# A change to a kernel

A Trainium2 kernel in raw Bass. Each change is traced through the code before it is run; then its result is given, and at the end why.

## The inputs

From the reference program:

~~~python
D_MODEL = 1024
BATCH = 1
SEQ = 512
DEPTH = 1
HEAD_DIM = 64
SB_WIDTH = D_MODEL // 2
N_HEADS_SB = SB_WIDTH // HEAD_DIM
DSA_WIDTH = D_MODEL // 2
N_HEADS_DSA = DSA_WIDTH // HEAD_DIM
KV_DIM = HEAD_DIM
IDX_HEADS = 8
IDX_DIM = 64
INDEX_TOPK_MAX = 256
BLOCK_Q = 128
REL_BUCKETS = 32
REL_MAX_DIST = 128
N_EXPERTS = 16
N_GROUPS = 4
EXPERTS_PER_GROUP = N_EXPERTS // N_GROUPS
TOP_K = 2
D_EXPERT = D_MODEL // 2
N_MOD = 6
EPS = 1e-6
IN_SIZES = [SB_WIDTH, SB_WIDTH, SB_WIDTH,
            DSA_WIDTH, KV_DIM, KV_DIM,
            IDX_HEADS * IDX_DIM, IDX_DIM, IDX_HEADS,
            D_MODEL, D_MODEL]
N_IN = int(sum(IN_SIZES))
IN_OFFSETS = [int(o) for o in np.cumsum(IN_SIZES)[:-1]]
kernel_name = "hybrid_stickbreak_dsa_grouped_moe_adaln"
_drawn_inputs = setup_inputs
def setup_inputs(seed: int = 0) -> dict:
    key = jax.random.key(seed)
    ks = jax.random.split(key, 20)
    f32 = jnp.float32
    nrm = lambda k, shape, s: jax.random.normal(k, shape, f32) * s
    return {
        "x": nrm(ks[0], (BATCH, SEQ, D_MODEL), 1.0),
        "c": nrm(ks[1], (BATCH, D_MODEL), 1.0),
        "w_ada": nrm(ks[2], (DEPTH, D_MODEL, N_MOD * D_MODEL), 0.5 * D_MODEL ** -0.5),
        "b_ada": nrm(ks[3], (DEPTH, N_MOD * D_MODEL), 0.02),
        "norm1_g": 1.0 + nrm(ks[4], (DEPTH, D_MODEL), 0.02),
        "w_in": nrm(ks[5], (DEPTH, D_MODEL, N_IN), D_MODEL ** -0.5),
        "q_norm_g": 1.0 + nrm(ks[6], (DEPTH, HEAD_DIM), 0.02),
        "k_norm_g": 1.0 + nrm(ks[7], (DEPTH, KV_DIM), 0.02),
        "rel_bias": nrm(ks[8], (REL_BUCKETS, N_HEADS_DSA), 0.5),
        "w_o_a": nrm(ks[9], (DEPTH, SB_WIDTH, D_MODEL), SB_WIDTH ** -0.5),
        "w_o_b": nrm(ks[10], (DEPTH, DSA_WIDTH, D_MODEL), DSA_WIDTH ** -0.5),
        "w_out": nrm(ks[11], (DEPTH, D_MODEL, D_MODEL), D_MODEL ** -0.5),
        "norm2_g": 1.0 + nrm(ks[12], (DEPTH, D_MODEL), 0.02),
        "router_w": nrm(ks[13], (D_MODEL, N_EXPERTS), D_MODEL ** -0.5),
        "router_b": nrm(ks[14], (N_EXPERTS,), 0.01),
        "w_gate": nrm(ks[15], (DEPTH, N_EXPERTS, D_MODEL, D_EXPERT), D_MODEL ** -0.5),
        "w_up": nrm(ks[16], (DEPTH, N_EXPERTS, D_MODEL, D_EXPERT), D_MODEL ** -0.5),
        "w_down": nrm(ks[17], (DEPTH, N_EXPERTS, D_EXPERT, D_MODEL), D_EXPERT ** -0.5),
    }
def setup_inputs(seed=0):
    import zlib
    import numpy as np
    out = dict(_drawn_inputs(seed))
    spreads = {}
    factors = {'norm1_g': 5.329,
     'q_norm_g': 8.0,
     'k_norm_g': 8.0,
     'rel_bias': 3.441,
     'norm2_g': 3.106,
     'router_b': 3.045}
    for name, (base, spread) in spreads.items():
        noise = np.random.default_rng([zlib.crc32(name.encode()), seed]).standard_normal(out[name].shape)
        drawn = base * np.exp(spread * noise) if base else spread * noise
        out[name] = __import__('jax').numpy.asarray(drawn.astype(out[name].dtype))
    for name, factor in factors.items():
        out[name] = (out[name] * factor).astype(out[name].dtype)
    return out
~~~

## The kernel

This version passes the check below. Parts that the changes do not touch are left out, as marked.

~~~python
from contextlib import ExitStack
import numpy as np
import concourse.bass as bass
from concourse import mybir
F32 = mybir.dt.float32
F32R = mybir.dt.float32r
BF16 = mybir.dt.bfloat16
I32 = mybir.dt.int32
ALU = mybir.AluOpType
ACT = mybir.ActivationFunctionType
AX = mybir.AxisListType
P = 128
D = 1024
S = 512
KD = D // P
NT = S // P
DH = 64
HEADS = 8
# ... lines 19 to 27 left out
BIAS_LEN = 640
# ... lines 29 to 39 left out
KVW = 2 * DH + HEADS
C_GB = C_GA + D
RAW = 4
SPL = 3
CH = 2048
# ... lines 45 to 55 left out
def hybrid_layer(nc, x, c, w_ada, b_ada, norm1_g, w_in, q_norm_g, k_norm_g, rel_bias, w_o_a, w_o_b,
# ... lines 57 to 60 left out
    def at(name, shape, dt, kb):
        assert BASE + kb * 1024 + int(np.prod(shape[1:])) * (2 if dt == BF16 else 4) <= 229368
        return nc.alloc_sbuf_tensor_at(name, [P] + shape, dt, offset=BASE + int(kb * 1024))
    raw = [at(f"raw{i}", [CH], F32, 8 * i) for i in range(RAW)]
    w_hi = [at(f"w_hi{i}", [CH], F32R, 32 + 16 * i) for i in range(SPL)]
    w_lo = [at(f"w_lo{i}", [CH], F32R, 40 + 16 * i) for i in range(SPL)]
    act_hi = at("act_hi", [KD, S], F32R, 80)
    act_lo = at("act_lo", [KD, S], F32R, 96)
# ... lines 69 to 72 left out
    xres = at("xres", [NT, D], F32, 112)
# ... lines 74 to 81 left out
    oaT = [at("oaT_hi", [4, S], F32R, 128), at("oaT_lo", [4, S], F32R, 136)]
    obT = [at("obT_hi", [4, S], F32R, 152), at("obT_lo", [4, S], F32R, 144)]
    va = at("va", [NT, HW], F32, 160)
    kiT = at("kiT", [S], F32, 168)
    kbT = at("kbT", [S], F32, 170)
    vb = at("vb", [NT, P], F32, 172)
    oh_sb = at("oh_sb", [BIAS_LEN], F32, 128)
# ... lines 89 to 99 stand in the diff
    ab = [at(f"ab{i}", [2, S - P * i], F32, 187 + (0, 4, 7, 9)[i]) for i in range(NT)]
    rel = at("relu_tmp", [2, S], F32, 197)
    lrow = [at(f"lrow{i}", [2, S], F32, 182 + 4 * i) for i in range(2)]
    pT = [at("pT0", [NT, S], F32, 190), at("pT1", [NT, S], F32, 160)]
    etmp = [at(f"etmp{i}", [S], F32, 198 + 2 * i) for i in range(2)]
    gate1 = at("gate1", [D], F32, 168)
    junk = at("junk", [D], F32, 128)
# ... lines 107 to 135 left out
    def tiny(name, shape, dt=F32):
        kb = small[0]
        n = int(np.prod(shape)) * (2 if dt == BF16 else 4)
        small[0] = kb + (n + 31) // 32 * 32 / 1024
        return at(name, shape, dt, kb)
    ident = tiny("ident", [P])
    ones = tiny("ones", [P])
    negones = tiny("negones", [P])
    negtri = tiny("negtri", [P])
    before = tiny("before", [P])
    identb = tiny("identb", [P], BF16)
    neg_ge = tiny("neg_ge", [P], BF16)
    neg_gt = tiny("neg_gt", [P], BF16)
# ... lines 149 to 154 stand in the diff
    epsc = tiny("epsc", [1])
    wi = tiny("wi", [NT, HEADS])
    st = tiny("st", [NT, 10])
    m8 = [tiny(f"m8_{i}", [8]) for i in range(2)]
    nmax = tiny("nmax", [4])
    rsum = tiny("rsum", [4])
    over_f = tiny("over_f", [1])
# ... lines 162 to 166 left out
    with ExitStack() as ctx:
        psum = ctx.enter_context(nc.psum_tensor("ps", [P, 8, 512], F32))
        ps = [psum[:, i, :] for i in range(8)]
        zt = [psum[:, 0:2, :], psum[:, 2:4, :]]
        sd = psum[:, 5:7, :]
        def sem(name):
            return ctx.enter_context(nc.semaphore(name))
        wk = w_in[0].rearrange("(c k p) n -> c p k n", k=4, p=P)
        def cols(buf, n0, n1, nk=4):
            return buf[:, :].rearrange("p (k n) -> p k n", k=nk)[:, :, n0:n1]
        chunks = []
        def add_w(name, pieces, nk=4):
            chunks.append((name, nk, pieces))
        def add_in(name, col):
            for h in range(2):
                add_w(name, [(0, 512, wk[h][:, :, col:col + 512])])
# ... lines 183 to 189 stand in the diff
                           (KVW, KVW + DH, wk[h][:, :, C_KI:C_KI + DH]),
                           (KVW + DH, KVW + 2 * DH, wk[h][:, :, C_KI:C_KI + DH])])
        add_in("qb", C_QB)
        add_in("qa", C_QA)
# ... lines 194 to 202 stand in the diff
        wk8 = w_in[0].rearrange("(k p) n -> p k n", p=P)
        for g in range(8):
            add_w(f"g{g}", [(0, 256, wk8[:, :, C_GA + 256 * g:C_GA + 256 * g + 256])], 8)
        oak = w_o_a[0].rearrange("(k p) n -> p k n", p=P)
        obk = w_o_b[0].rearrange("(k p) n -> p k n", p=P)
        for half in range(2):
            add_w(f"oa{half}", [(0, 512, oak[:, :, 512 * half:512 * half + 512])])
            add_w(f"ob{half}", [(0, 512, obk[:, :, 512 * half:512 * half + 512])])
        wo = w_out[0].rearrange("(c k p) n -> c p k n", k=4, p=P)
        for half in range(2):
            for h in range(2):
                add_w(f"wo{half}", [(0, 512, wo[h][:, :, 512 * half:512 * half + 512])])
        N_RAW = len(chunks)
        first = {}
        for n, ch in enumerate(chunks):
# ... lines 218 to 224 stand in the diff
        raw_slot = [n % RAW if n < N_PROJ else (n - N_PROJ) % 2 for n in range(N_RAW)]
        spl_slot = [w % SPL if w < W_PROJ else (w - W_PROJ) % 2 for w in range(N_W)]
        raw_prev = [max([m for m in range(n) if raw_slot[m] == raw_slot[n]], default=None) for n in range(N_RAW)]
        spl_prev = [max([v for v in range(w) if spl_slot[v] == spl_slot[w]], default=None) for w in range(N_W)]
        slot_count, fill = [0] * RAW, []
        for n, ch in enumerate(chunks):
            slot_count[raw_slot[n]] += 16 * len(ch[2])
            fill.append(slot_count[raw_slot[n]])
        raw_in = [sem(f"raw_in{i}") for i in range(RAW)]
# ... lines 234 to 240 stand in the diff
        gate_ps, gate_sb, gate_sig = sem("gates_ps"), sem("gates_sb"), sem("gates_sig")
        st_bias, st_mod, st_out = sem("st_bias"), sem("st_mod"), sem("st_out")
        const_ready = sem("const_ready")
        pool_chain = sem("pool_chain")
        dve_chain = sem("dve_chain")
        act_chain = sem("act_chain")
        sc_ready = sem("sc_ready")
# ... lines 248 to 254 stand in the diff
        oa_ps, oa_hi, oa_sp = sem("oa_ps"), sem("oa_hi"), sem("oa_sp")
        side_ps, side_sb = sem("side_ps"), sem("side_sb")
        score_ok, score_cut = sem("score_ok"), sem("score_cut")
        mask_ready = sem("mask_ready")
        l_ps, l_sb, p_exp, p_norm, pT_ps, pT_sb = (
            sem(n) for n in ("l_ps", "l_sb", "p_exp", "p_norm", "pT_ps", "pT_sb"))
        ob_ps, ob_hi, ob_sp = sem("ob_ps"), sem("ob_hi"), sem("ob_sp")
        merged_ok, m_hi, m_sp = sem("merged_ok"), sem("m_hi"), sem("m_sp")
        x1_ready, h2_ss, h2_sd, h2_rows, h2_hiR, h2_sp = (
            sem(n) for n in ("x1_ready", "h2_ss", "h2_sd", "h2_rows", "h2_hi_ready", "h2_split"))
        h2T_ps, h2T_sb, r_ps, r_exp, r_sel, pos_ps, route_ok = (
            sem(n) for n in ("h2T_ps", "h2T_sb", "router_ps", "router_exp", "route_sel", "pos_ps", "route_ok"))
        r_lg = sem("router_logits")
        sel_ready, hg_ps, hg_hi, hg_sp, g_ps, u_ps, silu_ok, hid_ok, hidT_ps, hidT_h, hidT_sp = (
            sem(n) for n in ("sel_ready", "hg_ps", "hg_hi", "hg_split", "gate_ps", "up_ps", "silu_ok", "hid_ok",
                             "hidT_ps", "hidT_hi", "hidT_split"))
        st_x1, idx_ok, y_sb, scat = sem("st_x1"), sem("slot_index"), sem("y_scaled"), sem("scattered")
# ... lines 272 to 278 stand in the diff
        SEGS += [("wo0", 0, False), ("wo1", 1, False)]
        seg_at = {name: n for n, (name, _, _) in enumerate(SEGS)}
        def seg_done(name, m):
            return 4 * seg_at[name] + m + 1
        def half_before(name):
            half = SEGS[seg_at[name]][1]
            return 4 * sum(1 for _, h, _ in SEGS[:seg_at[name]] if h == half)
        def bank(name, m):
            return ps[4 * SEGS[seg_at[name]][1] + m]
# ... lines 288 to 298 stand in the diff
                used.append((w_used, n_used))
        HP = HEADS // 2
        STEPS = [(hp, i) for hp in range(HP) for i in range(NT - 1, -1, -1)]
        def sp_tile(hp, i):
            return sp_late[i - 2][hp % 2] if i >= 2 else sp_soon[i]
        side_a = [[] for _ in STEPS]
# ... lines 305 to 316 left out
        def _(sp):
            sp.dma_start(c_col[:, :], c[0].rearrange("(k p) -> p k", p=P),
                         allow_slow_non_contiguous=True).then_inc(ld_c, 16)
            def load(n):
                if raw_prev[n] is not None:
                    sp.wait_ge(chunk_split, raw_prev[n] + 1)
                name, nk, pieces = chunks[n]
# ... lines 324 to 334 stand in the diff
            dv = w_down[0].rearrange("e (c k p) d -> e c p k d", k=2, p=P)
            def load_e(z, r, src, nk, e, h):
                sp.dma_start(e_raw[r][:, :].rearrange("p (k n) -> p k n", k=nk),
                             src[bass.ds(e, 1), h].rearrange("a p k n -> (a p) k n")).then_inc(e_in[r], 16)
            def stage_loads(X, e, z0, first_):
                for cc in range(4 if first_ else 6):
                    r = (z0 + cc) % E_RAW
                    z = EC * X + cc - (0 if first_ else 2)
                    if not first_ or not isinstance(X, int):
                        sp.wait_ge(e_split, z - E_RAW + 1) if not isinstance(z, int) or z >= E_RAW else None
                    if isinstance(z, int) and z < E_RAW:
                        if z < 2:
                            sp.wait_ge(m_sp, KD)
                        elif z == 2:
                            sp.wait_ge(seg_ready, seg_done("oa1", 3))
                        elif z < 5:
                            sp.wait_ge(chunk_split, N_RAW - 5 + z + 1)
                        else:
                            sp.wait_ge(r_ps, NT)
# ... lines 354 to 357 left out
            def pass_loads(X0):
# ... lines 359 to 363 left out
                for h in range(2):
                    z = EC * (X0 + N_EXP) - 2 + h
                    sp.wait_ge(e_split, z - E_RAW + 1)
                    load_e(z, (4 + h) % E_RAW, dv, 2, N_EXP - 1, h)
            pass_loads(0)
            sp.wait_ge(route_ok, 1)
# ... lines 370 to 375 left out
        def _(pool):
            n_chain = [0]
            def link(ins):
                n_chain[0] += 1
                ins.then_inc(pool_chain, 1)
                pool.wait_ge(pool_chain, n_chain[0])
            def tri(t, fill, op, base, cm, step):
# ... lines 383 to 389 stand in the diff
            tri(ident, 1.0, ALU.not_equal, 0, 1, -1)
            link(pool.memset(identb[:, :], 0.0))
            tri(identb, 1.0, ALU.not_equal, 0, 1, -1)
            link(pool.memset(ones[:, :], 1.0))
            link(pool.memset(negones[:, :], -1.0))
            link(pool.memset(negtri[:, :], -1.0))
# ... lines 396 to 407 left out
            pool.dma_start(qkg[:, 0:DH], q_norm_g.partition_broadcast(P).rearrange("p a d -> p (a d)")).then_inc(ld_small, 16)
            pool.dma_start(qkg[:, DH:2 * DH], k_norm_g.partition_broadcast(P).rearrange("p a d -> p (a d)")).then_inc(ld_small, 16)
            pool.dma_start(rw[:, :, :], router_w.rearrange("(k p) e -> p k e", p=P)).then_inc(ld_small, 16)
            pool.dma_start(rb[:, :], router_b.partition_broadcast(P)).then_inc(ld_small, 16)
            pool.wait_ge(bias_sb, 1)
            pool.dma_start(bias_d, bv_sb[0:HEADS, :]).then_inc(st_bias, 16)
            def toep_load(half, signal):
# ... lines 415 to 423 stand in the diff
                    pool.wait_ge(evac[0], half_before("ada1") + 4)
                    pool.dma_start(mod_d[0], modrow[0:1, :]).then_inc(st_mod, 16)
            pool.wait_ge(evac[1], half_before("ada2") + 4)
            pool.dma_start(mod_d[1], modrow[0:1, :]).then_inc(st_mod, 16)
            for i in range(1, NT):
                pool.wait_ge(score_ok, HEADS * i)
# ... lines 430 to 440 left out
            pool.dma_start(xres[:, :, :], x[0].rearrange("(t p) d -> p t d", p=P)).then_inc(ld_x2, 16)
            pool.dma_start(gate1[:, :], mod_d[0][:, 0:D].partition_broadcast(P).rearrange("p a d -> p (a d)")).then_inc(ld_g1, 16)
            pool.wait_ge(seg_ready, seg_done("ob1", 3))
            for dst, src in ((shift2, mod_d[0][:, D:2 * D]), (amp2, mod_d[1][:, 0:D]), (g2row, norm2_g)):
                pool.dma_start(dst[:, :], src.partition_broadcast(P).rearrange("p a d -> p (a d)")).then_inc(ld_r2, 16)
            ov = out[0].rearrange("(t p) d -> p t d", p=P)
            for tt in range(NT):
                pool.wait_ge(x1_ready, NT + tt + 1)
                pool.dma_start(ov[:, tt], xres[:, tt]).then_inc(st_x1, 16)
            pool.wait_ge(h2_sp, NT)
            pool.wait_ge(h2T_ps, 2 * NT)
            pool.dma_start(gate2[:, :], mod_d[1][:, D:2 * D].partition_broadcast(P).rearrange("p a d -> p (a d)")).then_inc(ld_g2, 16)
            pool.wait_ge(st_x1, 16 * NT)
            def scatter(X):
# ... lines 455 to 457 left out
                pool.indirect_dma_start(out[0], bass.IndirectOffsetOnAxis(slot_tok[:, X % 2:X % 2 + 1], 0),
                                        ys[X % 2][:, :], None, compute_op=ALU.add).then_inc(scat, 16)
# ... lines 460 to 469 left out
        def _(pe):
            def split_ready(n):
                pe.wait_ge(chunk_split, n + 1)
            def three(o, a, b, start, stop):
                pe.matmul(o, a[0], b[1], start=start, stop=False)
                pe.matmul(o, a[1], b[0], start=False, stop=False)
                return pe.matmul(o, a[0], b[0], start=False, stop=stop)
            def wpart(w, k, n0, n1):
                s_ = spl_slot[w]
                return (w_hi[s_][:, 512 * k + n0:512 * k + n1], w_lo[s_][:, 512 * k + n0:512 * k + n1])
            def seg(name, X, between=None):
                stationary = SEGS[seg_at[name]][2]
                if half_before(name):
                    pe.wait_ge(evac[SEGS[seg_at[name]][1]], half_before(name))
                raws = first[name]
                for ci, n in enumerate(raws):
                    split_ready(n)
                    if ci and between:
                        between()
                    for m in range(4):
                        for k in range(4):
                            kk = 4 * ci + k
                            go, end = ci == 0 and k == 0, ci == len(raws) - 1 and k == 3
                            xs = slice(0, S) if stationary else slice(P * m, P * m + P)
                            xx = tuple(part[:, kk, xs] for part in X)
                            if stationary:
                                last = three(bank(name, m)[:, :], wpart(w_of[n], k, P * m, P * m + P), xx, go, end)
                            else:
                                last = three(bank(name, m)[:, :], xx, wpart(w_of[n], k, 0, 512), go, end)
                        if ci == len(raws) - 1:
                            last.then_inc(seg_ready, 1)
                        elif m == 3:
                            last.then_inc(w_used, 1)
            def ada_seg(part):
                name = f"ada{part}"
                if half_before(name):
                    pe.wait_ge(evac[SEGS[seg_at[name]][1]], half_before(name))
                pe.wait_ge(chunk_split, first[name][-1] + 1)
                for m in range(4):
                    pe.matmul(bank(name, m)[:, :], ones[:, :], acc[part % 2][:, 512 * m:512 * m + 512],
                              start=True, stop=True).then_inc(seg_ready, 1)
            pe.wait_ge(const_ready, 1)
            pe.wait_ge(ld_rel, 32)
# ... lines 513 to 551 stand in the diff
            seg("qi", H, lambda: ada_seg(2))
            def head(t, h, c0, c1):
                o = DH * (h % 2)
                return t[o:o + DH, h // 2, c0:c1]
            def z(m):
                hp, i = STEPS[m]
                if m >= 2:
# ... lines 559 to 563 left out
            def z_ahead():
                pe.wait_ge(evac[0], half_before("oa0"))
# ... lines 566 to 568 left out
            def suffix(m):
                hp, i = STEPS[m]
                pe.wait_ge(sp_ready, m + 1)
                for r in range(2):
# ... lines 573 to 576 left out
                    last = pe.matmul(zt[m % 2][:, r, 0:P], identb[:, :], neg_ge[:, :], start=False, stop=True,
                                     skip_group_check=True)
# ... lines 579 to 591 left out
            def side_task(kind, a, hp):
# ... lines 593 to 596 left out
                if kind == "idx":
                    for r in range(2):
                        last = pe.matmul(sd[:, r, 0:P * (a + 1)], head(qiT, 2 * hp + r, P * a, P * a + P),
                                         kiT[DH * r:DH * r + DH, 0:P * (a + 1)], start=True, stop=True,
                                         skip_group_check=True)
# ... lines 602 to 610 left out
            def gates_to(end):
                while n_fill[0] < min(end, 128):
                    t = n_fill[0]
                    n_fill[0] += 1
                    b, kk = t // 8, t % 8
# ... lines 616 to 765 left out
            def up_chunk(X, cc, b, z0, z):
                pe.wait_ge(e_split, z + 1)
                s_ = (z0 + cc) % E_SPL
                for k in range(4):
                    kk = 4 * (cc % 2) + k
# ... lines 771 to 837 left out
        def _(act):
            n_chain = [0]
            def link(ins):
                n_chain[0] += 1
                ins.then_inc(act_chain, 1)
                act.wait_ge(act_chain, n_chain[0])
            def high(n):
                w = w_of[n]
                act.wait_ge(raw_in[raw_slot[n]], fill[n])
                if spl_prev[w] is not None:
                    act.wait_ge(*used[spl_prev[w]])
                nk = chunks[n][1]
                top = max(b for _, b, _ in chunks[n][2])
                act.activation(cols(w_hi[spl_slot[w]], 0, top, nk), cols(raw[raw_slot[n]], 0, top, nk), ACT.Copy
# ... lines 852 to 880 stand in the diff
                for m in range(4):
                    act.wait_ge(seg_ready, seg_done(name, m))
# ... lines 883 to 891 stand in the diff
                    act.activation(modrow[0:1, 512 * m:512 * m + 512], bank(name, m)[0:1, :], ACT.Copy
                                   ).then_inc(evac[SEGS[seg_at[name]][1]], 1)
            act.wait_ge(seg_ready, seg_done("misc", 0))
            act.activation(kiT[:, :], bank("misc", 0)[:, :], ACT.Copy).then_inc(evac[1], 1)
            for r in range(2):
                act.wait_ge(seg_ready, seg_done("misc", 1 + r))
                kv = bank("misc", 1 + r)[:, 0:2 * KVW].rearrange("p (t n) -> p t n", t=2)
                rows = slice(2 * r, 2 * r + 2)
                for c_ in range(2):
# ... lines 901 to 907 stand in the diff
                act.wait_ge(seg_ready, seg_done("qb", m))
                act.activation(qkn[:, m, 0:8, :].rearrange("p h d -> p (h d)"), bank("qb", m)[:, :], ACT.Copy
                               ).then_inc(evac[0], 1)
            high(next(todo))
            act.wait_ge(qk_var, 1)
            act.activation(st[:, :, :], st[:, :, :], ACT.Sqrt, bias=epsc[:, 0:1], scale=1.0 / DH).then_inc(qk_sd, 1)
# ... lines 914 to 927 left out
            def side_task(kind, a, hp):
# ... lines 929 to 936 left out
                elif a < 2:
                    act.activation(qbT[:, 2 * a:2 * a + 2, :], sd[:, :, :], ACT.Copy, scale=SCALE).then_inc(side_sb, 1)
                else:
                    act.activation(kbT[:, :], sd[:, 0, :], ACT.Copy).then_inc(side_sb, 1)
            def soft(m):
# ... lines 942 to 949 left out
                act.activation(t, t, ACT.Ln, bias=1.0).then_inc(z_soft, 1)
            def weights(m):
# ... lines 952 to 955 left out
                act.activation(ab[i][:, :, :], zt[m % 2][:, :, 0:S - P * i], ACT.Exp).then_inc(a_ready, 1)
            def oa_high(hp):
                act.wait_ge(oa_ps, hp + 1)
                act.activation(oaT[0][:, hp, :], ps[4][:, :], ACT.Copy).then_inc(oa_hi, 1)
# ... lines 960 to 987 left out
            def exps(p):
# ... lines 989 to 991 left out
                for r in range(2):
                    c_ = 2 * (p % 2) + r
                    act.activation(lrow[p % 2][:, r, 0:w], lrow[p % 2][:, r, 0:w], ACT.Exp, bias=nmax[:, c_:c_ + 1],
                                   accum_out=rsum[:, c_:c_ + 1]).then_inc(p_exp, 1)
# ... lines 996 to 1086 left out
            for tt in range(NT):
                act.wait_ge(r_lg, 1)
                act.activation(comb[:, tt, :], comb[:, tt, :], ACT.Exp, bias=nmax[:, tt:tt + 1],
                               accum_out=rsum[:, tt:tt + 1]).then_inc(r_exp, 1)
# ... lines 1091 to 1143 left out
        def _(dve):
            n_chain = [0]
            def link(ins):
                n_chain[0] += 1
                ins.then_inc(dve_chain, 1)
                dve.wait_ge(dve_chain, n_chain[0])
            def low(n):
# ... lines 1151 to 1155 left out
                dve.tensor_tensor(lo, r, hi.bitcast(F32), ALU.subtract).then_inc(chunk_split, 1)
            def ada_step(n):
                part, k = int(chunks[n][0][3]), n_ada[0] % KD
                n_ada[0] += 1
                if k == 0:
                    dve.wait_ge(ld_bada[part], 16)
                dve.wait_ge(raw_in[raw_slot[n]], fill[n])
                a = acc[part % 2][:, :]
                dve.scalar_tensor_tensor(out=a, in0=raw[raw_slot[n]][:, :], scalar=sc_col[:, k:k + 1], in1=a,
                                         op0=ALU.mult, op1=ALU.add).then_inc(chunk_split, 1)
                dve.wait_ge(chunk_split, n + 1)
            n_ada = [0]
            dve.wait_ge(sc_ready, 1)
            todo = iter(range(N_RAW))
            def raw_chunks(count):
                for _ in range(count):
# ... lines 1172 to 1211 stand in the diff
            dve.tensor_reduce(st[:, :, :], qk_sq[:, :, :, :], AX.X, ALU.add).then_inc(qk_var, 1)
            dve.wait_ge(qk_sd, 1)
            link(dve.reciprocal(st[:, :, :], st[:, :, :]))
            for tt in range(NT):
                link(dve.tensor_tensor(qkn[:, tt], qkn[:, tt], st[:, tt, :].unsqueeze(2).broadcast_to([P, 10, DH]), ALU.mult))
            dve.wait_ge(ld_small, 64)
# ... lines 1218 to 1237 left out
            def side_task(kind, a, hp):
# ... lines 1239 to 1246 left out
                for r in range(2):
                    h = 2 * hp + r
                    if h == 0:
                        dve.tensor_scalar(sc, rel[:, r, 0:w], wi[:, a, h:h + 1], None, ALU.mult).then_inc(score_ok, 1)
                    else:
                        dve.scalar_tensor_tensor(out=sc, in0=rel[:, r, 0:w], scalar=wi[:, a, h:h + 1], in1=sc,
                                                 op0=ALU.mult, op1=ALU.add).then_inc(score_ok, 1)
# ... lines 1254 to 1335 left out
            def gated(name):
                half, k = int(name[2]), {"a": 0, "b": 1}[name[1]]
# ... lines 1338 to 1475 left out
            def hg_low(X, u):
                dve.wait_ge(hg_hi, 2 * X + u + 1)
                part = lambda t: t[:, :, 2 * u:2 * u + 2, :].rearrange("p b k s -> p k b s")
# ... lines 1479 to 1558 left out
~~~

## The check

Each version is built for the chip and then run in the instruction-level simulator with its race detector on. The run must end, and the outputs must be finite and agree with the reference within bounds. A version can fail by a data race, a semaphore race, a deadlock, NaN or inf, wrong values, a read of memory that it has not written, or a refusal by the build. The simulator fills memory that was never written with NaN and refuses most reads of bytes that still belong to an earlier tile.

## Change 1, to the kernel above

~~~diff
--- before.py
+++ after.py
@@ -89,11 +89,9 @@
     rel_sb = at("rel_sb", [HEADS], F32, 131)
     bv_sb = at("bv_sb", [BIAS_LEN], F32, 132)
     acc = [at(f"acc{i}", [2 * D], F32, 174 + 8 * i) for i in range(2)]
-    hn = [at(f"hn{i}", [D], F32, 182 + 4 * i) for i in range(2)]
+    xT = at("xT", [4, S], F32, 136)
+    hfull = at("hfull", [4, S], F32, 144)
     modrow = at("modrow", [2 * D], F32, 190)
-    shift1 = at("shift1", [D], F32, 190)
-    amp1 = at("amp1", [D], F32, 194)
-    g1row = at("g1row", [D], F32, 198)
     qk_sq = at("qk_sq", [NT, 10, DH], F32, 152)
     sp_late = [[at(f"sp{i}{b}", [2, S - P * i], F32, 174 + b * 3 + (i == 2)) for b in range(2)] for i in (2, 3)]
     sp_soon = [at(f"sp{i}", [2, S - P * i], F32, 180 + 4 * i) for i in range(2)]
@@ -149,6 +147,8 @@
     iota = tiny("iota", [P])
     c_col = tiny("c_col", [KD])
     sc_col = tiny("sc_col", [KD])
+    g1_col = tiny("g1_col", [KD])
+    mod1 = tiny("mod1", [2, 2, 4])
     qkg = tiny("qkg", [2 * DH])
     rw = tiny("rw", [KD, N_EXP])
     rb = tiny("rb", [N_EXP])
@@ -183,7 +183,12 @@
         ada = w_ada[0].rearrange("(k p) n -> k p n", p=P)
         ada_list = [(f"ada{part}", 1, [(0, 2 * D, ada[k][:, part * 2 * D:(part + 1) * 2 * D].unsqueeze(1))])
                     for part in range(3) for k in range(KD)]
-        chunks += ada_list[:KD]
+        for half in range(2):
+            for j in range(4):
+                src = w_ada[0][2 * P * j:2 * P * j + 2 * P].rearrange("(k p) n -> p k n", p=P)
+                a = 512 * half
+                add_w(f"ad{half}", [(0, 512, src[:, :, a:a + 512]), (512, 1024, src[:, :, D + a:D + a + 512])], 2)
+        N_MOD1 = len(chunks)
         for h in range(2):
             add_w("misc", [(0, 2 * DH, wk[h][:, :, C_KVB:C_KVB + 2 * DH]),
                            (2 * DH, 2 * DH + HEADS, wk[h][:, :, C_WI:C_WI + HEADS]),
@@ -194,9 +199,11 @@
         add_in("ka", C_KA)
         add_in("qi", C_QI)
         add_in("va", C_VA)
-        mixed, rest = chunks[:KD], ada_list[KD:]
-        for ch, n in zip(chunks[KD:], (1, 2, 2, 2, 2, 2, 2, 2, 1, 0, 0, 0)):
-            mixed += [ch] + rest[:n]
+        proj = chunks[N_MOD1:]
+        mixed = chunks[0:4] + [proj[0], proj[2]] + chunks[4:8] + [proj[1], proj[3]]
+        rest = ada_list[KD:]
+        for ch, n in zip(proj[4:], (3, 3, 3, 3, 4, 0, 0, 0)):
+            mixed += rest[:n] + [ch]
             rest = rest[n:]
         chunks = mixed
         N_PROJ = len(chunks)
@@ -218,7 +225,7 @@
             first.setdefault(ch[0], []).append(n)
         w_of = {}
         for n, ch in enumerate(chunks):
-            if not ch[0].startswith("ada"):
+            if not ch[0].startswith("ad"):
                 w_of[n] = len(w_of)
         N_W = len(w_of)
         W_PROJ = w_of[N_PROJ]
@@ -234,7 +241,8 @@
         chunk_split = sem("chunk_split")
         hi_ready = sem("hi_ready")
         w_used = sem("w_used")
-        ld_x, ld_c, ld_rows, ld_small, ld_rel = (sem(n) for n in ("ld_x", "ld_c", "ld_rows", "ld_small", "ld_rel"))
+        ld_x = [sem(f"ld_x_tile{i}") for i in range(NT)]
+        ld_c, ld_g1c, ld_small, ld_rel = (sem(n) for n in ("ld_c", "ld_g1col", "ld_small", "ld_rel"))
         ld_toepA, ld_toepB, ld_x2, ld_g1, ld_r2, ld_g2 = (
             sem(n) for n in ("ld_toepA", "ld_toepB", "ld_x2", "ld_gate1", "ld_rows2", "ld_gate2"))
         ld_bada = [sem(f"ld_bada{i}") for i in range(3)]
@@ -248,7 +256,9 @@
         bias_ps, bias_sb = sem("bias_ps"), sem("bias_sb")
         seg_ready = sem("seg_ready")
         evac = [sem("evac_low"), sem("evac_high")]
-        h_ss, h_rs, h_rows, hT_ps, hT_hi, hT_sp = (sem(n) for n in ("h_ss", "h_rs", "h_rows", "hT_ps", "hT_hi", "hT_sp"))
+        h_ss, h_sd, h_rs, h_rows, xT_ps, xT_sb, hT_hi, hT_sp = (
+            sem(n) for n in ("h_ss", "h_sd", "h_rs", "h_rows", "xT_ps", "xT_sb", "hT_hi", "hT_sp"))
+        mod1_ps, mod1_sb, h_full = sem("mod1_ps"), sem("mod1_sb"), sem("h_full")
         qk_var, qk_sd, qk_norm = sem("qk_var"), sem("qk_sd"), sem("qk_norm")
         z_ps, z_soft, sp_ready, s_ps, a_ready = (
             sem(n) for n in ("z_ps", "z_soft", "sp_ready", "s_ps", "a_ready"))
@@ -272,7 +282,7 @@
         tab_ok, ws_ps, posm_ok = sem("slot_table"), sem("slot_ps"), sem("posm_ok")
         e_in = [sem(f"expert_in{i}") for i in range(E_RAW)]
         e_top, e_split, e_used = sem("expert_hi"), sem("expert_split"), sem("expert_used")
-        SEGS = [("ada0", 0, None), ("misc", 1, None), ("qb", 0, False), ("qa", 1, True), ("ada1", 0, None),
+        SEGS = [("misc", 1, None), ("qb", 0, False), ("qa", 1, True), ("ada1", 0, None),
                 ("ka", 1, True), ("ada2", 1, None), ("qi", 0, True), ("va", 1, False)]
         for half in range(2):
             SEGS += [(f"oa{half}", 0, True), (f"ob{half}", 1, True)]
@@ -288,11 +298,11 @@
         used, n_used = [], 0
         for n, ch in enumerate(chunks):
             name = ch[0]
-            if name[:3] == "ada":
+            if name[:2] == "ad":
                 continue
             if name[0] == "g":
                 used.append((gate_ps, 2 * int(name[1]) + 2))
-            elif n == first[name][-1] or name == "misc":
+            elif n == first[name][-1]:
                 used.append((seg_ready, seg_done(name, 3)))
             else:
                 n_used += 1
@@ -324,11 +334,10 @@
                 r = raw_slot[n]
                 for a, b, src in pieces:
                     sp.dma_start(cols(raw[r], a, b, nk), src).then_inc(raw_in[r], 16)
-            for n in range(3):
-                load(n)
-            sp.dma_start(xres[:, :, :], x[0].rearrange("(t p) d -> p t d", p=P)).then_inc(ld_x, 16)
-            sp.dma_start(g1row[:, :], norm1_g.partition_broadcast(P).rearrange("p a d -> p (a d)")).then_inc(ld_rows, 16)
-            for n in range(3, N_RAW):
+            xv = x[0].rearrange("(t p) d -> p t d", p=P)
+            for tt in range(NT):
+                sp.dma_start(xres[:, tt], xv[:, tt]).then_inc(ld_x[tt], 16)
+            for n in range(N_RAW):
                 load(n)
             gv = w_gate[0].rearrange("e (c k p) f -> e c p k f", k=4, p=P)
             uv = w_up[0].rearrange("e (c k p) f -> e c p k f", k=4, p=P)
@@ -383,7 +392,10 @@
                 link(pool.affine_select(out=t[:, :], in_=t[:, :], compare_op=op, fill=fill, base=base,
                                         pattern=[[step, P]], channel_multiplier=cm))
             link(pool.memset(acc[0][:, :], 0.0))
-            pool.dma_start(acc[0][0:1, :], b_ada[:, 0:2 * D]).then_inc(ld_bada[0], 16)
+            pool.dma_start(acc[0][0:1, :].rearrange("a (h t n) -> a h t n", h=2, t=2),
+                           b_ada[:, 0:2 * D].rearrange("a (t h n) -> a h t n", h=2, t=2)).then_inc(ld_bada[0], 16)
+            pool.dma_start(g1_col[:, :], norm1_g[0].rearrange("(k p) -> p k", p=P),
+                           allow_slow_non_contiguous=True).then_inc(ld_g1c, 16)
             pool.dma_start(oh_sb[0:BUCKETS, :], onehot).then_inc(ld_rel, 16)
             pool.dma_start(rel_sb[0:BUCKETS, :], rel_bias).then_inc(ld_rel, 16)
             link(pool.memset(ident[:, :], 0.0))
@@ -415,9 +427,8 @@
                 pool.dma_start(toep[half][:, :, :], bass.AP(tensor=bias_d.tensor, offset=1 + 4 * half * BIAS_LEN,
                                                             ap=[[1, P], [BIAS_LEN, 4], [1, S]])).then_inc(signal, 16)
             for part in (1, 2):
-                if part == 1:
-                    pool.wait_ge(hT_ps, 2 * NT)
-                pool.wait_ge(seg_ready, seg_done("ada0", 3))
+                if part == 2:
+                    pool.wait_ge(mod1_ps, 2)
                 link(pool.memset(acc[part % 2][:, :], 0.0))
                 pool.dma_start(acc[part % 2][0:1, :], b_ada[:, part * 2 * D:(part + 1) * 2 * D]).then_inc(ld_bada[part], 16)
                 if part == 2:
@@ -513,39 +524,65 @@
             pe.matmul(ps[6][0:HEADS, 0:512], rel_sb[0:BUCKETS, :], oh_sb[0:BUCKETS, 0:512], start=True, stop=True)
             pe.matmul(ps[7][0:HEADS, 0:BIAS_LEN - 512], rel_sb[0:BUCKETS, :], oh_sb[0:BUCKETS, 512:BIAS_LEN],
                       start=True, stop=True).then_inc(bias_ps, 1)
-            ada_seg(0)
             for tt in range(NT):
                 pe.wait_ge(h_rows, tt + 1)
-                for g in range(2):
-                    n = 2 * tt + g
-                    if n == 0:
-                        pe.wait_ge(bias_sb, 1)
-                    if n >= 4:
-                        pe.wait_ge(hT_sp, n - 3)
+                if tt == 0:
+                    pe.wait_ge(bias_sb, 1)
+                for k in range(KD):
+                    last = pe.transpose(ps[k][:, P * tt:P * tt + P], xres[:, tt, P * k:P * k + P], ident[:, :])
+            last.then_inc(xT_ps, 1)
+            def mod1_cols(half):
+                split_ready(first[f"ad{half}"][-1])
+                for j in range(8):
+                    a = 1024 * half + P * j
+                    last = pe.matmul(ps[7][:, 8 * half + j:8 * half + j + 1], acc[0][:, a:a + P], ones[:, 0:1],
+                                     start=True, stop=True)
+                last.then_inc(mod1_ps, 1)
+            H = (act_hi, act_lo)
+            def misc_part(ci):
+                n = first["misc"][ci]
+                w = w_of[n]
+                split_ready(n)
+                b0 = bank("misc", 0)
+                for k in range(4):
+                    kk = 4 * ci + k
+                    last = three(b0[:, :], wpart(w, k, KVW, KVW + 2 * DH), tuple(x_[:, kk, :] for x_ in H), kk == 0,
+                                 kk == KD - 1)
+                if ci:
+                    last.then_inc(seg_ready, 1)
+                for tt in range(NT):
+                    o = bank("misc", 1 + tt // 2)[:, KVW * (tt % 2):KVW * (tt % 2) + KVW]
                     for k in range(4):
-                        last = pe.transpose(ps[4 + n % 4][:, P * k:P * k + P],
-                                            hn[tt % 2][:, 512 * g + P * k:512 * g + P * k + P], ident[:, :])
-                    last.then_inc(hT_ps, 1)
-            pe.wait_ge(hT_sp, 2 * NT)
-            H = (act_hi, act_lo)
-            pe.wait_ge(evac[1], half_before("misc"))
-            ma, mb = first["misc"]
-            split_ready(mb)
-            def misc_group(o, n0, n1, tt):
-                for kk in range(KD):
-                    w = w_of[(ma, mb)[kk // 4]]
-                    if tt is None:
-                        last = three(o, wpart(w, kk % 4, n0, n1), tuple(x_[:, kk, :] for x_ in H), kk == 0, kk == KD - 1)
-                    else:
-                        last = three(o, tuple(x_[:, kk, P * tt:P * tt + P] for x_ in H), wpart(w, kk % 4, n0, n1),
-                                     kk == 0, kk == KD - 1)
-                return last
-            misc_group(bank("misc", 0)[:, :], KVW, KVW + 2 * DH, None).then_inc(seg_ready, 1)
-            for tt in range(NT):
-                last = misc_group(bank("misc", 1 + tt // 2)[:, KVW * (tt % 2):KVW * (tt % 2) + KVW], 0, KVW, tt)
-                if tt % 2:
-                    last.then_inc(seg_ready, 1 + tt // 2)
-            seg("qb", H)
+                        kk = 4 * ci + k
+                        last = three(o, tuple(x_[:, kk, P * tt:P * tt + P] for x_ in H), wpart(w, k, 0, KVW), kk == 0,
+                                     kk == KD - 1)
+                    if ci and tt % 2:
+                        last.then_inc(seg_ready, 1 + tt // 2)
+                if not ci:
+                    last.then_inc(w_used, 1)
+            def qb_part(ci):
+                n = first["qb"][ci]
+                w = w_of[n]
+                split_ready(n)
+                for m in range(4):
+                    for k in range(4):
+                        kk = 4 * ci + k
+                        last = three(bank("qb", m)[:, :], tuple(x_[:, kk, P * m:P * m + P] for x_ in H),
+                                     wpart(w, k, 0, 512), kk == 0, kk == KD - 1)
+                    if ci:
+                        last.then_inc(seg_ready, 1)
+                if not ci:
+                    last.then_inc(w_used, 1)
+            pe.wait_ge(xT_sb, 4)
+            mod1_cols(0)
+            pe.wait_ge(hT_sp, 4)
+            misc_part(0)
+            qb_part(0)
+            mod1_cols(1)
+            pe.wait_ge(hT_sp, KD)
+            misc_part(1)
+            qb_part(1)
+            pe.wait_ge(mod1_sb, 2)
             seg("qa", H)
             ada_seg(1)
             seg("ka", H)
@@ -852,29 +889,39 @@
                                ).then_inc(hi_ready, 1)
             act.wait_ge(ld_c, 16)
             act.activation(sc_col[:, :], c_col[:, :], ACT.Silu).then_inc(sc_ready, 1)
-            act.wait_ge(bias_ps, 1)
-            act.activation(bv_sb[0:HEADS, 0:512], ps[6][0:HEADS, 0:512], ACT.Copy)
-            act.activation(bv_sb[0:HEADS, 512:BIAS_LEN], ps[7][0:HEADS, 0:BIAS_LEN - 512], ACT.Copy).then_inc(bias_sb, 1)
-            act.wait_ge(ld_x, 16)
             for tt in range(NT):
-                act.activation(hn[tt % 2][:, :], xres[:, tt, :], ACT.Square, accum_out=st[:, tt, 0:1]).then_inc(h_ss, 1)
+                act.wait_ge(ld_x[tt], 16)
+                act.activation(hfull[:, 2 * (tt % 2):2 * (tt % 2) + 2, :].rearrange("p a b -> p (a b)"), xres[:, tt, :],
+                               ACT.Square, accum_out=st[:, tt, 0:1]).then_inc(h_ss, 1)
                 if tt < NT - 1:
                     act.wait_ge(h_ss, tt + 1)
             act.wait_ge(h_ss, NT)
             act.wait_ge(const_ready, 1)
-            act.activation(st[:, :, 1:2], st[:, :, 0:1], ACT.Sqrt, bias=epsc[:, 0:1], scale=1.0 / D).then_inc(h_rs, 1)
+            act.activation(st[:, :, 1:2], st[:, :, 0:1], ACT.Sqrt, bias=epsc[:, 0:1], scale=1.0 / D).then_inc(h_sd, 1)
+            act.wait_ge(h_rs, 1)
+            for tt in range(NT):
+                act.activation(xres[:, tt, :], xres[:, tt, :], ACT.Copy, scale=st[:, tt, 1:2]).then_inc(h_rows, 1)
+            act.wait_ge(bias_ps, 1)
+            act.activation(bv_sb[0:HEADS, 0:512], ps[6][0:HEADS, 0:512], ACT.Copy)
+            act.activation(bv_sb[0:HEADS, 512:BIAS_LEN], ps[7][0:HEADS, 0:BIAS_LEN - 512], ACT.Copy).then_inc(bias_sb, 1)
             raws = [n for n in range(N_RAW) if n in w_of]
             todo = iter(raws)
-            for _ in range(2):
-                high(next(todo))
-            for m in range(2):
-                act.wait_ge(seg_ready, seg_done("ada0", m))
-                act.activation(shift1[:, 512 * m:512 * m + 512], bank("ada0", m)[:, :], ACT.Copy).then_inc(evac[0], 1)
-            for n in range(2 * NT):
-                act.wait_ge(hT_ps, n + 1)
-                tt, g = n // 2, n % 2
-                act.activation(act_hi[:, 4 * g:4 * g + 4, P * tt:P * tt + P],
-                               ps[4 + n % 4][:, :].rearrange("p (k s) -> p k s", k=4), ACT.Copy).then_inc(hT_hi, 1)
+            def h_high(half):
+                act.wait_ge(mod1_sb, half + 1)
+                for i in range(4):
+                    k = 4 * half + i
+                    src = xT[:, i, :] if half else ps[k][:, :]
+                    act.activation(act_hi[:, k, :], src, ACT.Identity, bias=mod1[:, half, 0, i:i + 1],
+                                   scale=mod1[:, half, 1, i:i + 1]).then_inc(hT_hi, 1)
+            for i in range(4):
+                act.wait_ge(xT_ps, 1)
+                act.activation(xT[:, i, :], ps[4 + i][:, :], ACT.Copy).then_inc(xT_sb, 1)
+            high(next(todo))
+            h_high(0)
+            high(next(todo))
+            act.wait_ge(xT_sb, 4)
+            h_high(1)
+            high(next(todo))
             high(next(todo))
             def seg_copy(name, dst, scale=1.0):
                 half = SEGS[seg_at[name]][1]
@@ -883,9 +930,7 @@
                     act.activation(dst[:, m, :], bank(name, m)[:, :], ACT.Copy, scale=scale).then_inc(evac[half], 1)
             def mod_rows(part):
                 name = f"ada{part}"
-                if part == 1:
-                    act.wait_ge(h_rows, NT)
-                else:
+                if part == 2:
                     act.wait_ge(st_mod, 16)
                 for m in range(4):
                     act.wait_ge(seg_ready, seg_done(name, m))
@@ -901,7 +946,6 @@
                     act.activation(vb[:, rows, DH * c_:DH * c_ + DH], kv[:, :, DH:2 * DH], ACT.Copy)
                     act.activation(qkn[:, rows, 8 + c_, :], kv[:, :, 0:DH], ACT.Copy)
                 act.activation(wi[:, rows, :], kv[:, :, 2 * DH:KVW], ACT.Copy).then_inc(evac[1], 1 + r)
-            high(next(todo))
             high(next(todo))
             high(next(todo))
             for m in range(4):
@@ -1172,40 +1216,49 @@
                     n = next(todo, None)
                     if n is not None:
                         low(n) if n in w_of else ada_step(n)
-            raw_chunks(KD)
-            dve.wait_ge(h_rs, 1)
-            link(dve.reciprocal(st[:, :, 1:2], st[:, :, 1:2]))
-            dve.wait_ge(ld_rows, 16)
-            for m in range(2, 4):
-                dve.wait_ge(seg_ready, seg_done("ada0", m))
-                a = 512 * (m - 2)
-                dve.scalar_tensor_tensor(out=amp1[:, a:a + 512], in0=bank("ada0", m)[:, :], scalar=1.0,
-                                         in1=g1row[:, a:a + 512], op0=ALU.add, op1=ALU.mult).then_inc(evac[0], 1)
-            dve.wait_ge(evac[0], 4)
-            for tt in range(NT):
-                if tt >= 2:
-                    dve.wait_ge(hT_ps, 2 * (tt - 1))
-                link(dve.scalar_tensor_tensor(out=hn[tt % 2][:, :], in0=xres[:, tt, :], scalar=st[:, tt, 1:2],
-                                              in1=amp1[:, :], op0=ALU.mult, op1=ALU.mult))
-                dve.tensor_tensor(hn[tt % 2][:, :], hn[tt % 2][:, :], shift1[:, :], ALU.add).then_inc(h_rows, 1)
-                if tt >= 1:
-                    for g in range(2):
-                        n = 2 * (tt - 1) + g
-                        dve.wait_ge(hT_hi, n + 1)
-                        dst = act_lo[:, 4 * g:4 * g + 4, P * (tt - 1):P * tt]
-                        dve.tensor_tensor(dst, ps[4 + n % 4][:, :].rearrange("p (k s) -> p k s", k=4),
-                                          act_hi[:, 4 * g:4 * g + 4, P * (tt - 1):P * tt].bitcast(F32), ALU.subtract
-                                          ).then_inc(hT_sp, 1)
-                if tt == 1:
-                    raw_chunks(1)
-            for g in range(2):
-                n = 2 * (NT - 1) + g
-                dve.wait_ge(hT_hi, n + 1)
-                dve.tensor_tensor(act_lo[:, 4 * g:4 * g + 4, P * (NT - 1):S],
-                                  ps[4 + n % 4][:, :].rearrange("p (k s) -> p k s", k=4),
-                                  act_hi[:, 4 * g:4 * g + 4, P * (NT - 1):S].bitcast(F32), ALU.subtract
-                                  ).then_inc(hT_sp, 1)
-            raw_chunks(first["ka"][0] + 1 - KD - 1)
+            dve.wait_ge(h_sd, 1)
+            dve.reciprocal(st[:, :, 1:2], st[:, :, 1:2]).then_inc(h_rs, 1)
+            def mod1_step(half):
+                for _ in range(4):
+                    n = next(todo)
+                    if n == 0:
+                        dve.wait_ge(ld_bada[0], 16)
+                    dve.wait_ge(raw_in[raw_slot[n]], fill[n])
+                    a = acc[0][:, 1024 * half:1024 * half + 1024]
+                    for q in range(2):
+                        k = n_ada[0] % KD
+                        n_ada[0] += 1
+                        last = dve.scalar_tensor_tensor(out=a, in0=raw[raw_slot[n]][:, 1024 * q:1024 * q + 1024],
+                                                        scalar=sc_col[:, k:k + 1], in1=a, op0=ALU.mult, op1=ALU.add)
+                        if q == 0:
+                            link(last)
+                    last.then_inc(chunk_split, 1)
+                    dve.wait_ge(chunk_split, n + 1)
+            def h_low(half):
+                dve.wait_ge(mod1_ps, half + 1)
+                cols_ = ps[7][:, 8 * half:8 * half + 8]
+                dve.tensor_copy(mod1[:, half, 0, :], cols_[:, 0:4])
+                if half == 0:
+                    dve.wait_ge(ld_g1c, 16)
+                dve.scalar_tensor_tensor(out=mod1[:, half, 1, :], in0=cols_[:, 4:8], scalar=1.0,
+                                         in1=g1_col[:, 4 * half:4 * half + 4], op0=ALU.add, op1=ALU.mult).then_inc(mod1_sb, 1)
+                dve.wait_ge(mod1_sb, half + 1)
+                for i in range(4):
+                    k = 4 * half + i
+                    src = xT[:, i, :] if half else ps[k][:, :]
+                    dve.tensor_scalar(hfull[:, i, :], src, mod1[:, half, 1, i:i + 1], mod1[:, half, 0, i:i + 1],
+                                      ALU.mult, ALU.add).then_inc(h_full, 1)
+                    dve.wait_ge(h_full, k + 1)
+                    dve.wait_ge(hT_hi, k + 1)
+                    dve.tensor_tensor(act_lo[:, k, :], hfull[:, i, :], act_hi[:, k, :].bitcast(F32), ALU.subtract
+                                      ).then_inc(hT_sp, 1)
+            mod1_step(0)
+            raw_chunks(1)
+            h_low(0)
+            raw_chunks(1)
+            mod1_step(1)
+            h_low(1)
+            raw_chunks(first["ka"][0] + 1 - 10)
             dve.wait_ge(evac[0], half_before("ada1"))
             qv = qkn[:, :, :, :].rearrange("p t h d -> p (t h d)")
             link(dve.tensor_tensor(qk_sq[:, :, :, :].rearrange("p t h d -> p (t h d)"), qv, qv, ALU.mult))
~~~

### Trace

1. The diff in order.
- Buffers: `hn`, `shift1`, `amp1`, `g1row` go. `xT` (136..144 KiB) and `hfull` (144..152) arrive, with tiny `g1_col`, `mod1`.
- Chunks: `ad0`/`ad1` (4 each, nk=2) replace ada0. The order is re-mixed, and `w_of`/`used` test "ad".
- Semaphores: `ld_x` per tile, `ld_g1c`, `h_sd`, `xT_ps`, `xT_sb`, `mod1_ps`, `mod1_sb`, `h_full`. SEGS loses ada0.
- SP: x loads first. Pool: b_ada permuted, g1_col loaded, acc[1] memset unwaited, acc[0] refill behind `mod1_ps` 2.
- PE: transposes into ps[0..7], `mod1_cols` into ps[7], `misc_part` (ps[4..6]) and `qb_part` (ps[0..3]) split by contraction half.
- ACT: squares, scaling, bias copies, `h_high`. DVE: `mod1_step`, `h_low`.

2. Chunk order. 0-3 are ad0, 4 misc0, 5 qb0, 6-9 ad1, 10 misc1, 11 qb1. Then three ada, 15 qa0, three ada, 19 qa1, three ada, 23 ka0, three ada, 27 ka1, four ada, 32-33 qi, 34-35 va. The counts (3,3,3,3,4) use all 16. ada1 ends at 21. DVE takes 4+1+1+4 = 10 chunks, then 23+1-10 = 14, reaching ka0. The constant agrees.

3. Do the modulation sums pair the right rows? Chunk j holds rows 256j..256j+255 as two blocks; `k = n_ada[0] % KD` gives 2j and 2j+1. Half 1 starts at 8 % 8 = 0, and ada1 at 16 % 8 = 0. Within a chunk, `link(last)` separates the two updates of `a`; between chunks the `chunk_split` wait does. The bias row is permuted to (h t n), matching columns 1024*half + 512*t. `mod1_cols` with j=0..3 gives shift and j=4..7 scale, as `h_low` slices them. Correct.

4. Loads. Each ad chunk has two pieces, 32 increments, and `fill` adds `16 * len(ch[2])`. Chunk 4 reuses slot 0 after `chunk_split` 1. Each x tile has its own semaphore, which suits DMAs that do not complete in order.

5. Norm. ACT squares tile tt into half of `hfull`, and waits `h_ss` tt+1 before the next. Sqrt raises `h_sd`; DVE takes the reciprocal and raises `h_rs`; ACT scales xres in place and raises `h_rows`. PE transposes after `h_rows`. `bias_sb` is raised after those scalings, but the bias matmuls need only `const_ready` and `ld_rel`, so no cycle forms. `bias_sb` also frees ps[6] and ps[7]. Could the in-place Copy with a pointer scale be refused? The Trainium skill's ScalarE page gives scale as an immediate or a [128,1] pointer, but does not say whether the builder treats Copy apart; this stays a small doubt.

6. PSUM hand-over. `xT_ps` 1 follows all 32 transposes. ACT empties ps[4..7] into xT, and PE waits `xT_sb` 4 before `mod1_cols(0)` writes ps[7]. DVE reads ps[7] and ps[0..3], ACT reads ps[0..3]; DVE waits `hT_hi` before each `hT_sp`, so `pe.wait_ge(hT_sp, 4)` covers both readers before `qb_part(0)`. `mod1_cols(1)` rewrites ps[7] columns 8..15 after that same wait, when the DVE reads of columns 0..7 are over. No bank conflict appears.

7. `mod1` on ACT: only the second DVE write increments `mod1_sb`. VectorE is strict FIFO and the second write's completion follows the first. DVE's own reads are behind `dve.wait_ge(mod1_sb, half + 1)`. `hfull` is rewritten by DVE only after `h_sd`, hence after the squares. Its slot i in half 1 follows the subtraction of half 0 on the same queue, with chunk waits between.

8. Progress. ACT runs high(misc0), h_high(0), high(qb0), h_high(1), high(misc1), high(qb1). h_high(1) needs `mod1_ps` 2, which PE raises after `qb_part(0)`. That needs chunk_split 6, which DVE reaches before `mod1_step(1)`. high(qb1), w=3, has spl_prev w=0 and waits `w_used` 1 from `misc_part(0)`. The pool's wait `mod1_ps` 2 is reachable. Segment totals: misc gives 1+1+2 = 4, qb 4. `half_before("qa")` is 4 and misc evacuations are 1+1+2 = 4. No cycle.

9. misc accumulation. `o = bank("misc", 1 + tt // 2)[:, KVW * (tt % 2):KVW * (tt % 2) + KVW]`, with KVW = 136. So tt=0 takes columns 0..135 of ps[5] and tt=1 takes 136..271 of the same bank; tt=2 and tt=3 share ps[6]. Does each group close before its neighbour starts? Removed `misc_group` ran kk 0..7 for one tt. Now `misc_part(0)` runs:
- tt=0, kk 0..3, start at kk==0, no stop.
- tt=1, kk 0..3, start at kk==0, in ps[5].

The Trainium skill's PSUM page says a `first_mm` matmul clears the bits of its whole 2 KiB bank over the written quadrants, leaving data. All four quadrants are written. After tt=1's first matmul, the bits of columns 0..135 are clear while tt=0's half sum remains.

10. `misc_part(1)`, tt=0, kk=4: `three(..., kk == 0, ...)` passes start=False. The bits are clear, so its first matmul `pe.matmul(o, a[0], b[1], start=False...)` overwrites the half sum with a high-by-low product. The remaining matmuls add on. Tile 0 thus holds only features 512..1023. tt=1 was the last start in ps[5]; its bits are set and it sums correctly. tt=2 is lost likewise in ps[6], tt=3 kept. No line restores the bits or adds the lost half.

11. Does anything else share the hazard? misc bank 0 holds one group in ps[4], and qb has one bank per m, each started once. `mod1_cols(1)` starts only in ps[7]. Those are sound.

12. Reach. ACT copies these columns to `vb`, `qkn` rows 8/9 and `wi` for tiles 0 and 2. Keys are normalised afterwards but point another way; values for 256 of 512 tokens lack half their contraction, and index weights too. All attention over tile 0 and tile 2 keys changes. Values stay finite.

13. Small spaces. `g1_col` and `mod1` add 32 + 64 bytes; the total cannot be formed from the printed lines. xT at 136 clears bv_sb, which ends at 134.5 KiB.

14. Weighing. The lost half sum is certain on every schedule. No race or cycle was found. `skip_group_check` hints that a group check may object to the open groups first, but its rule is not printed, so a refusal is the lesser possibility. The forecast is finite, wrong values.

Verdict before the run: it gives wrong values (chance of passing: 4 in 100).

### Result

The version failed with a data race.

~~~text
PsumBankConflict: PSUM bank conflict (core 0): Activation READ(ps) and the earlier DVE READ(ps) both use PSUM bank 0, partitions 0-31, and nothing orders them: the earlier instruction is DVE instruction #13 and engine Activation is only synchronized with DVE instructions through #12.
Prior Instruction I-6246 : DVE TensorScalarPtr wait:S[mod1_sb]>=1 out=[dt.float32@hfull_88_set:[[2048, 128], [1, 512]]] in=[dt.float32@ps_set:[[4096, 128], [1, 512]], dt.float32@mod1_154_set+4:[[16, 128], [1, 1]], dt.float32@mod1_154_set:[[16, 128], [1, 1]]] op0=AluOpType.mult reverse0=False op1=AluOpType.add reverse1=False apply_transpose=False is_tensor_scalar_addr=False is_scalar_tensor_tensor=False is_tensor_tensor_scan=False negate_second_output=False  update:S[h_full]++1
Current Instruction I-5046 : ACT Activation wait:S[mod1_sb]>=1 out=[dt.float32r@act_hi_59_set:[[4096, 128], [1, 512]]] in=[dt.float32@ps_set:[[4096, 128], [1, 512]], dt.float32@mod1_154_set:[[16, 128], [1, 1]], dt.float32@mod1_154_set+4:[[16, 128], [1, 1]], 0] func=ActivationFunctionType.Identity  update:S[hT_hi]++1
~~~

## Trying a fix

The message names two readers of PSUM bank 0: ACT's Identity activation from `h_high(0)` and DVE's `tensor_scalar` from `h_low(0)`, instruction #13. Both wait only for `mod1_sb` 1, which covers DVE through #12; `hT_hi` orders only DVE's later subtraction. The change made both read `src = ... ps[k][:, :]`, and two engines' reads of one bank and quadrant collide. ACT must wait for `h_full` k+1 in half 0; DVE raises that before it waits for `hT_hi`. Half 1 reads `xT` in SBUF. Steps 9 and 10 hold a second fault: interleaved starts in ps[5] and ps[6]. Opening only tiles 0 and 2 in `misc_part(0)`, and running 1 and 3 whole afterwards, keeps groups sequential; chunk misc0 must then stay until `seg_done("misc", 3)`.

~~~diff
--- before.py
+++ after.py
@@ -303,5 +303,5 @@
             if name[0] == "g":
                 used.append((gate_ps, 2 * int(name[1]) + 2))
-            elif n == first[name][-1]:
+            elif n == first[name][-1] or name == "misc":
                 used.append((seg_ready, seg_done(name, 3)))
             else:
@@ -552,13 +552,13 @@
                     last.then_inc(seg_ready, 1)
                 for tt in range(NT):
+                    if not ci and tt % 2:
+                        continue
                     o = bank("misc", 1 + tt // 2)[:, KVW * (tt % 2):KVW * (tt % 2) + KVW]
-                    for k in range(4):
-                        kk = 4 * ci + k
-                        last = three(o, tuple(x_[:, kk, P * tt:P * tt + P] for x_ in H), wpart(w, k, 0, KVW), kk == 0,
-                                     kk == KD - 1)
+                    for kk in range(0 if tt % 2 else 4 * ci, 4 * ci + 4):
+                        wt = w_of[first["misc"][kk // 4]]
+                        last = three(o, tuple(x_[:, kk, P * tt:P * tt + P] for x_ in H), wpart(wt, kk % 4, 0, KVW),
+                                     kk == 0, kk == KD - 1)
                     if ci and tt % 2:
                         last.then_inc(seg_ready, 1 + tt // 2)
-                if not ci:
-                    last.then_inc(w_used, 1)
             def qb_part(ci):
                 n = first["qb"][ci]
@@ -912,4 +912,6 @@
                     k = 4 * half + i
                     src = xT[:, i, :] if half else ps[k][:, :]
+                    if not half:
+                        act.wait_ge(h_full, k + 1)
                     act.activation(act_hi[:, k, :], src, ACT.Identity, bias=mod1[:, half, 0, i:i + 1],
                                    scale=mod1[:, half, 1, i:i + 1]).then_inc(hT_hi, 1)
~~~

DVE's read of each bank now ends before ACT's starts, and the later `hT_hi` wait closes no cycle. Misc tiles get all eight terms, with one open group per bank. The new risk is weight slot 0: qb1 waits for `seg_ready` 4, but misc1 is split earlier in slot 2, so the wait is reachable. The `w_used` count shifts by one on both sides, with qb0 now first. Left-out lines or another hidden race remain the main doubt. Chance of passing: 82 in 100.

The patched version passed the check.

The run confirms that the patched version ends without a race and with values in bounds; it was not run on a chip. The `h_full` wait cures the collision and gives up the overlap of the two half-0 reads of a bank. The misc hunks give up part of the early start: tiles 1 and 3 run whole in `misc_part(1)`, and misc0 holds its slot until then. No run tested either group of edits alone.

## Why change 1 failed

The deciding rule is in the message and agrees with the Trainium skill's PSUM page: two engines may not access one bank and quadrant at the same time, even when both only read.

Before the change, DVE ran `dve.wait_ge(hT_hi, n + 1)` ahead of its read of `ps[4 + n % 4]`, so ACT's read of that bank had ended.

A chip would be harmed if the reads overlapped: the page reports `PSUM_COLLISION`, status 1004, and mostly wrong data for colliding reads, ScalarE against VectorE included.

The trace in hindsight. Step 6 went wrong. It wrote "DVE reads ps[7] and ps[0..3], ACT reads ps[0..3]" and ended "No bank conflict appears." It checked only that PE's later writes follow both readers, and assumed that two readers need no order. Step 14's "No race or cycle was found" inherits the error, and its weighing sets wrong values against a refusal and leaves the race out. Step 12 says too much with "All attention": `ka` and `va` are segments of their own and do not come from these columns.

The fault of steps 9 and 10 follows from the code and the page's zero-region rule, but it was not run on its own. The patched version does not have it: in ps[5] and ps[6] the odd tile's `start` comes after the even tile's last matmul. That start clears bits and leaves data, so the finished sum stays.

To carry over. When a change makes ScalarE and VectorE both read a matmul or transpose result, check that the two reads of each bank and quadrant are ordered with each other, not only with the next TensorE write; one semaphore releasing both engines does not order them.
